# A change to a kernel

A Trainium2 kernel in Tile for eight cores. Each change is traced through the code before it is run; then its result is given, and at the end why.

## The inputs

From the reference program:

~~~python
D_MODEL = 2048
BATCH = 1
SEQ = 256
DEPTH = 1
CHUNK = 64
D_PLE = 256
FOX_HEAD_DIM = 64
FOX_WIDTH = D_MODEL // 2
FOX_HEADS = FOX_WIDTH // FOX_HEAD_DIM
Q_BLOCK = 128
SSD_HEAD_DIM = 64
SSD_WIDTH = D_MODEL // 2
SSD_HEADS = SSD_WIDTH // SSD_HEAD_DIM
SSD_GROUPS = 2
SSD_STATE = 128
SSD_CONV = 4
SSD_CONV_DIM = SSD_WIDTH + 2 * SSD_GROUPS * SSD_STATE
MIX_WIDTH = FOX_WIDTH + SSD_WIDTH
IN_SPLITS = [
    FOX_WIDTH,
    FOX_WIDTH,
    FOX_WIDTH,
    FOX_HEADS,
    SSD_WIDTH,
    SSD_GROUPS * SSD_STATE,
    SSD_GROUPS * SSD_STATE,
    SSD_WIDTH,
    SSD_HEADS,
]
IN_COLS = int(sum(IN_SPLITS))
D_FF = 5632
FFN_CONV = 3
EPS = 1e-6
kernel_name = "hybrid_fox_ssd_convffn_ple"
_drawn_inputs = setup_float32
def setup_float32(seed: int = 0) -> dict:
    key = jax.random.key(0)
    ks = jax.random.split(key, 24)
    f32 = jnp.float32
    def nrm(k, shape, scale):
        return jax.random.normal(k, shape, f32) * scale
    def gain(k, shape):
        return 1.0 + 0.05 * jax.random.normal(k, shape, f32)
    dt0 = jnp.exp(jax.random.uniform(ks[8], (DEPTH, SSD_HEADS), f32,
                                     np.log(1e-3).astype(np.float32), np.log(1e-1).astype(np.float32)))
    dt_bias = dt0 + jnp.log(-jnp.expm1(-dt0))
    return {
        "x": jax.random.normal(ks[0], (BATCH, SEQ, D_MODEL), f32),
        "p": jax.random.normal(ks[1], (DEPTH, BATCH, SEQ, D_PLE), f32),
        "mix_norm_w": gain(ks[2], (DEPTH, D_MODEL)),
        "w_in": nrm(ks[3], (DEPTH, D_MODEL, IN_COLS), D_MODEL ** -0.5),
        "fox_forget_bias": jax.random.uniform(ks[4], (DEPTH, FOX_HEADS), f32, 1.0, 4.0),
        "ssd_conv_w": nrm(ks[5], (DEPTH, SSD_CONV, SSD_CONV_DIM), SSD_CONV ** -0.5),
        "ssd_conv_b": nrm(ks[6], (DEPTH, SSD_CONV_DIM), 0.02),
        "ssd_dt_bias": dt_bias,
        "ssd_A_log": jnp.log(jax.random.uniform(ks[7], (DEPTH, SSD_HEADS), f32, 1.0, 16.0)),
        "ssd_D": gain(ks[9], (DEPTH, SSD_HEADS)),
        "ssd_norm_w": gain(ks[10], (DEPTH, SSD_WIDTH)),
        "w_out": nrm(ks[11], (DEPTH, MIX_WIDTH, D_MODEL), MIX_WIDTH ** -0.5),
        "ffn_norm_w": gain(ks[12], (DEPTH, D_MODEL)),
        "w_gate_up": nrm(ks[13], (DEPTH, D_MODEL, 2 * D_FF), D_MODEL ** -0.5),
        "ffn_conv_w": nrm(ks[14], (DEPTH, FFN_CONV, D_FF), FFN_CONV ** -0.5),
        "ffn_conv_b": nrm(ks[15], (DEPTH, D_FF), 0.02),
        "w_down": nrm(ks[16], (DEPTH, D_FF, D_MODEL), D_FF ** -0.5),
        "ple_norm_w": gain(ks[17], (DEPTH, D_MODEL)),
        "w_ple_gate": nrm(ks[18], (DEPTH, D_MODEL, D_MODEL), D_MODEL ** -0.5),
        "w_ple_proj": nrm(ks[19], (DEPTH, D_PLE, D_MODEL), D_PLE ** -0.5),
        "final_norm_w": gain(ks[20], (D_MODEL,)),
    }
def setup_float32(seed=0):
    import zlib
    import numpy as np
    out = dict(_drawn_inputs(seed))
    spreads = {}
    factors = {'ssd_conv_b': 3.428, 'ffn_conv_b': 6.964, 'ple_norm_w': 8.0}
    for name, (base, spread) in spreads.items():
        noise = np.random.default_rng([zlib.crc32(name.encode()), seed]).standard_normal(out[name].shape)
        drawn = base * np.exp(spread * noise) if base else spread * noise
        out[name] = __import__('jax').numpy.asarray(drawn.astype(out[name].dtype))
    for name, factor in factors.items():
        out[name] = (out[name] * factor).astype(out[name].dtype)
    return out
def setup_inputs():
    return {k: jnp.asarray(v).astype(jnp.bfloat16) for k, v in setup_float32(0).items()}
~~~

## The kernel

This version passes the check below. Parts that the changes do not touch are left out, as marked.

~~~python
from contextlib import ExitStack
from concourse import mybir
import concourse.bass as bass
ALU = mybir.AluOpType
AF = mybir.ActivationFunctionType
AX = mybir.AxisListType
AXES = ("core_a", "core_b", "hbm")
EPS = 1e-6
NEG = -1e30
DEPTH = 5
CS = (0, 128, 384)
def input_shard_spec():
    return {
        "fox_forget_bias": (None, AXES),
        "ssd_dt_bias": (None, AXES),
        "ssd_A_log": (None, AXES),
        "ssd_D": (None, AXES),
# ... lines 18 to 20 left out
        "ffn_conv_w": (None, None, AXES),
        "ffn_conv_b": (None, AXES),
# ... lines 23 to 34 left out
def kernel(tc, ins, outs):
    nc = tc.nc
    bf = mybir.dt.bfloat16
    f32 = mybir.dt.float32
    out = outs[0]
# ... lines 40 to 45 stand in the diff
            tc.psum_pool(name="mm", bufs=5) as PM, tc.psum_pool(name="mx", bufs=3) as PX, ExitStack() as es:
        ee = ExitStack()
        E = ee.enter_context(tc.sbuf_pool(name="early", bufs=1))
        win = ins["w_in"][0].rearrange("(k p) c -> p k c", p=128)
# ... lines 50 to 58 stand in the diff
            G.affine_select(out=c[:], in_=c[:], pattern=pattern, compare_op=op, fill=fill, base=0,
                            channel_multiplier=cm)
            return c
        idb = const("idb", bf, 0.0, 1.0, [[-1, 128]], 1, ALU.not_equal)
# ... lines 63 to 67 left out
        cbz = W.tile([128, 512], bf, name="cbz")
        V.memset(cbz[:], 0.0)
        on_h = W.tile([128, 128], bf, name="on_h")
        V.memset(on_h[:], 0.5)
        hp = W.tile([128, 4, 2], bf, name="hp")
        cvr = E.tile([4, 512], bf, name="cvr")
        pr2 = W.tile([5, 128], bf, name="pr2")
        G.dma_start(out=pr2[4:5, :], in_=ins["ssd_norm_w"][0:1, :])
        G.dma_start(out=pr2[0:2, :], in_=ins["ffn_norm_w"][0].rearrange("(a b) -> a b", b=128))
        G.dma_start(out=pr2[2:4, :], in_=ins["ple_norm_w"][0].rearrange("(a b) -> a b", b=128))
# ... lines 78 to 110 stand in the diff
            if len(chain) >= DEPTH:
                tc.add_manual_dep(d.ins, chain[-DEPTH].ins.name,
                                  mybir.DependencyInfo(mybir.DependencyClass.Sync, mybir.DependencyReason.DATA), reason="prefetch depth")
            chain.append(d)
        wo = W.tile([128, 16, 256], bf, name="wo")
        wov = ins["w_out"][0].rearrange("(k p) c -> p k c", p=128)
# ... lines 117 to 119 left out
        wguv = ins["w_gate_up"][0].rearrange("(k p) c -> p k c", p=128)
        for a, b in ((0, 384), (384, 704)):
            for g in range(2):
                for c in range(0, 16, 2):
                    wload(wgu[:, c:c + 2, g, a:b], wguv[:, c:c + 2, bass.ds(pid * 704 + (g * 5632 + a), b - a)])
        wd = W.tile([128, 8, 6, 256], bf, name="wd")
        V.memset(wd[64:128, :, 5, :], 0.0)
        wdv = ins["w_down"][0].rearrange("(r q) c -> r q c", q=704)
# ... lines 128 to 132 left out
        wload(pt[:], ins["p"][0, 0].rearrange("(t p) d -> p t d", p=128))
        wpp = W.tile([128, 2, 256], bf, name="wpp")
        wload(wpp[:], ins["w_ple_proj"][0].rearrange("(k p) c -> p k c", p=128))
        fnb = W.tile([128, 256], bf, name="fnb")
        wload(fnb[:], ins["final_norm_w"][:].partition_broadcast(128))
# ... lines 138 to 142 left out
        V.memset(onf[:], 1.0)
        oc2 = W.tile([128, 1], bf, name="oc2")
        V.memset(oc2[:], 1.0 / 2048)
        oc4 = W.tile([128, 1], bf, name="oc4")
# ... lines 147 to 153 stand in the diff
        es.enter_context(tc.manual_schedule(engines={mybir.EngineType.PE, mybir.EngineType.DVE, mybir.EngineType.Activation,
                                             mybir.EngineType.Pool}))
        def warm(n):
            ps = PM.tile([128, 512], f32, name="pm")
            for i in range(n):
# ... lines 159 to 168 stand in the diff
        rsb = W.tile([128, 2, 128], f32, name="rsb")
        junk = E.tile([128, 2048], bf, name="junk")
        def xprep(t):
            tsl = slice(t * 128, t * 128 + 128)
            for g in range(4):
                ps = PM.tile([128, 4, 128], bf, name="pm")
                for k in range(4):
                    kk = 4 * g + k
                    T.transpose(ps[:, k, :], xt[:, t, kk * 128:(kk + 1) * 128], idb[:])
                V.tensor_tensor(out=hT[:, 4 * g:4 * g + 4, tsl], in0=ps[:],
                                in1=mixw[:, 4 * g:4 * g + 4].unsqueeze(2).to_broadcast([128, 4, 128]), op=ALU.mult)
            S.activation(junk[:], xt[:, t, :], AF.Square, accum_out=ssq[:, t:t + 1])
            V.tensor_scalar(ssq[:, t:t + 1], ssq[:, t:t + 1], 1.0 / 2048, EPS, ALU.mult, ALU.add)
            G.tensor_tensor(out=rsc[:, t:t + 1], in0=ssq[:, t:t + 1], in1=mhalf[:], op=ALU.pow)
        def xstat(t):
            ps = PX.tile([128, 128], f32, name="px")
            T.matmul(ps[:], rsc[:, t:t + 1].to_broadcast([128, 128]), idf[:], start=True, stop=True)
            S.copy(rsb[:, t, :], ps[:])
        def rs(t, n):
            return rsb[:, t, :].unsqueeze(1).to_broadcast([128, n, 128])
        z4 = W.tile([128, 2, 4], f32, name="z4")
        sp = W.tile([128, 2, 4], f32, name="sp")
        e4 = W.tile([128, 2, 4], f32, name="e4")
# ... lines 192 to 205 stand in the diff
            S.activation(Ah[:], hp[:, 2, :], AF.Exp)
            S.activation(e4[:], e4[:], AF.Ln, bias=1.0)
        def gates_b():
            V.scalar_tensor_tensor(sp[:], z4[:], 0.0, e4[:], ALU.max, ALU.add)
# ... lines 210 to 222 stand in the diff
            V.tensor_copy(cvc[:], ps[:])
            for i in range(3):
                for k in range(4):
                    V.tensor_scalar(cdg[:, i, k, :], idb[:], cvc[:, i, k:k + 1], 0.5, ALU.mult, ALU.mult)
# ... lines 227 to 266 stand in the diff
        def bcol(ap):
            return ap.to_broadcast([128, 128])
        pes = {}
        def fox_a(t, hook=None):
            nk = t + 1
            sc = PX.tile([128, 2, 256], f32, name="px")
            for h in range(2):
                if h and hook:
                    hook()
                T.matmul(sc[:, h, 0:128 * nk], qT[:, h, t * 128:t * 128 + 128], kT[:, 0:128 * nk], start=True, stop=False)
# ... lines 277 to 280 left out
                T.matmul(sc[:, h, t * 128:t * 128 + 128], idb[:], mkq[:], start=False, stop=True)
            nm = K2.tile([128, 2], f32, name="nm")
            V.tensor_reduce(nm[:], sc[:, :, 0:128 * nk], AX.X, ALU.max, negate=True)
            pe = K2.tile([128, 2, 256], bf, name="pe")
            sm = K2.tile([128, 2], f32, name="sm")
            for h in range(2):
                S.activation(pe[:, h, 0:128 * nk], sc[:, h, 0:128 * nk], AF.Exp, bias=nm[:, h:h + 1],
                             accum_out=sm[:, h:h + 1])
            V.reciprocal(sm[:], sm[:])
            for h in range(2):
                V.tensor_scalar(pe[:, h, 0:128 * nk], pe[:, h, 0:128 * nk], sm[:, h:h + 1], None, ALU.mult)
            pes[t] = pe
        def fox_t(t):
            nk, pe = t + 1, pes[t]
            pT = PX.tile([128, 2, 2, 128], bf, name="px")
            for h in range(2):
                for b in range(nk):
                    T.transpose(pT[:, h, b, :], pe[:, h, b * 128:(b + 1) * 128], idb[:])
            pes[t] = pT
        def fox_v(t):
            nk, pT = t + 1, pes[t]
            pTs = K1.tile([128, 2, 2, 128], bf, name="pTs")
            V.tensor_copy(pTs[:, :, 0:nk, :], pT[:, :, 0:nk, :])
            yp = PX.tile([128, 128], f32, name="px")
            for h in range(2):
                for b in range(nk):
                    T.matmul(yp[:], vn[:, b, 64 * h:64 * h + 128], pTs[:, h, b, :], start=(h == 0 and b == 0),
                             stop=(h == 1 and b == nk - 1))
            S.copy(pay[t][:, 0:128], yp[:])
        def conv(t):
            tsl = slice(t * 128, t * 128 + 128)
            cv = PX.tile([128, 3, 128], f32, name="px")
            for i in range(3):
                for k in range(4):
                    T.matmul(cv[:, i, :], cdg[:, i, k, :], uc[:, i, t * 128 + k:t * 128 + k + 128], start=(k == 0), stop=False)
                T.matmul(cv[:, i, :], cbz[:, CS[i]:CS[i] + 128], on_h[:], start=False, stop=True)
            th = K2.tile([128, 3, 128], f32, name="th")
            S.activation(th[:], cv[:], AF.Tanh)
            V.scalar_tensor_tensor(xbc[:, :, tsl], th[:], 1.0, cv[:], ALU.add, ALU.mult)
        sst = ({}, {})
        def decay(t):
            ab = PX.tile([128, 4, 128], f32, name="px")
            for h in range(2):
                T.matmul(ab[:, h, :], bcol(dA[:, t, h:h + 1]), tri[:], start=True, stop=False)
                T.matmul(ab[:, h, :], idb[:], mkl[:], start=False, stop=True)
                if t == 1:
                    T.matmul(ab[:, 2 + h, :], bcol(dA[:, t, h:h + 1]), tri[:], start=True, stop=True)
            cl = PX.tile([128, 2, 2], f32, name="px")
            T.matmul(cl[:, 0, :], tri[:], dA[:, t, :], start=True, stop=True)
            if t == 1:
                T.matmul(cl[:, 1, :], sgt[:], dA[:, 0, :], start=True, stop=True)
            na = K2.tile([128, 2, 2], f32, name="na")
            V.tensor_scalar(na[:, 0, :], cl[:, 0, :], -1.0, None, ALU.mult)
            if t == 1:
                V.tensor_copy(na[:, 1, :], cl[:, 1, :])
            de = K1.tile([128, 4, 128], f32, name="de")
            for h in range(2):
                S.activation(de[:, h, :], ab[:, h, :], AF.Exp, bias=na[:, 0, h:h + 1])
                if t == 1:
                    S.activation(de[:, 2 + h, :], ab[:, 2 + h, :], AF.Exp, bias=na[:, 1, h:h + 1])
            sst[t]['de'] = de
# ... lines 342 to 349 stand in the diff
            de = sst[t]['de']
            gp = PX.tile([128, 2, 128], f32, name="px")
            T.matmul(gp[:, 0, :], xbc[:, 1, tsl], xbc[:, 2, tsl], start=True, stop=True)
            if t == 1:
                T.matmul(gp[:, 1, :], xbc[:, 1, 0:128], xbc[:, 2, tsl], start=True, stop=True)
            xp = PX.tile([128, 128], bf, name="px")
            T.transpose(xp[:], xbc[:, 0, tsl], idb[:])
            V.tensor_copy(ends(xn[:, t, :]), xp[:].rearrange("p (a b) -> p a b", a=2))
            wm = K1.tile([128, 4, 128], bf, name="wm")
            for h in range(2):
                V.scalar_tensor_tensor(wm[:, h, :], de[:, h, :], sp[:, t, 2 + h:3 + h], gp[:, 0, :], ALU.mult, ALU.mult)
                if t == 1:
                    V.scalar_tensor_tensor(wm[:, 2 + h, :], de[:, 2 + h, :], sp[:, 0, 2 + h:3 + h], gp[:, 1, :],
                                           ALU.mult, ALU.mult)
            sst[t]['wm'] = wm
        def ssd_b(t):
            tsl = slice(t * 128, t * 128 + 128)
            tz, wm = sst[t]['tz'], sst[t]['wm']
            yp = PX.tile([128, 128], f32, name="px")
            T.matmul(yp[:], ddg[:], xbc[:, 0, tsl], start=True, stop=False)
            for h in range(2):
                hs = slice(64 * h, 64 * h + 128)
                if t == 1:
# ... lines 373 to 379 stand in the diff
            sst[t]['sq'] = sq
        def ssd_c(t):
            ss = PX.tile([128, 1], f32, name="px")
            T.matmul(ss[:], sst[t]['sq'][:], oc1[:], start=True, stop=True)
            V.tensor_scalar(pay[t].f[:, 128:129], ss[:], EPS / 8, None, ALU.add)
        def gather(dst, src, t):
            with tc.collective(replica_groups=groups, shared_outs=[dst.f[:]], sems=1, stream="s%d" % t) as cc:
                (recv,) = cc.sems
                inc = cc.remote_dma_broadcast_einops(dst.f[:], src.f[:], remote_sem=recv, repeat="R p f -> S p R f")
                cc.wait_inc(recv, inc, acquire=[dst.f[:]])
        def fold(out, v):
            a = K2.tile([128, 4], f32, name="fa")
            G.tensor_tensor(out=a[:], in0=v[:, 0:4], in1=v[:, 4:8], op=ALU.add)
            b = K2.tile([128, 2], f32, name="fb")
            G.tensor_tensor(out=b[:], in0=a[:, 0:2], in1=a[:, 2:4], op=ALU.add)
            G.tensor_tensor(out=out, in0=b[:, 0:1], in1=b[:, 1:2], op=ALU.add)
        def rstd_col(ev, late=False):
            st = K2.tile([128, 1], f32, name="st")
            (V.tensor_reduce if late else fold)(st[:], ev.f[:, :, 128:129].rearrange("p r o -> p (r o)"),
                                                *((AX.X, ALU.add) if late else ()))
            G.tensor_tensor(out=st[:], in0=st[:], in1=mhalf[:], op=ALU.pow)
            return st
        def rstd_bc(st, name):
            ps = PX.tile([128, 128], f32, name="px")
            T.matmul(ps[:], bcol(st[:]), idf[:], start=True, stop=True)
# ... lines 405 to 419 stand in the diff
        def pay_b(dst, sqs, col, scale=1.0):
            ss = PX.tile([128, 1], f32, name="px")
            for i, q in enumerate(sqs):
                T.matmul(ss[:], q, col, start=(i == 0), stop=(i == len(sqs) - 1))
            V.tensor_scalar(dst, ss[:], scale * EPS / 8, None, ALU.add)
        def out_proj(t, st):
            tsl = slice(t * 128, t * 128 + 128)
            sq = K2.tile([128, 2, 128], bf, name="sqx")
            for j in range(2):
                ps = PM.tile([128, 2, 128], f32, name="pm")
                js = slice(128 * j, 128 * j + 128)
                for k in range(8):
                    T.matmul(ps[:, 1, :], wo[:, 8 + k, js], yev[t][:, k, 128:256], start=(k == 0), stop=(k == 7))
                for k in range(8):
                    T.matmul(ps[:, 0, :], wo[:, k, js], yev[t][:, k, 0:128], start=(k == 0), stop=False)
                T.matmul(ps[:, 0, :], idb[:], xoT[:, j, tsl], start=False, stop=True)
                if j == 0:
                    r = rstd_bc(st, "rs1")
                tm = K2.tile([128, 128], f32, name="tm")
                V.tensor_tensor(out=tm[:], in0=ps[:, 1, :], in1=r[:], op=ALU.mult)
                V.tensor_tensor(out=x1[:, j, tsl], in0=ps[:, 0, :], in1=tm[:], op=ALU.add)
# ... lines 441 to 447 stand in the diff
                n = 128 if i < 5 else 64
                T.transpose(ps[0:n, i, :], fcr[:, i * 128:i * 128 + n], idb[0:4, 0:4])
            V.tensor_scalar(fcc[:, 0:5, :], ps[:, 0:5, :], 0.5, None, ALU.mult)
            V.tensor_scalar(fcc[0:64, 5, :], ps[0:64, 5, :], 0.5, None, ALU.mult)
        def tail_weights():
            for g in range(2):
                V.tensor_copy(wtl[:, :, 64 * g:64 * g + 64], wgu[:, :, g, 640:704])
        def gate_up(t, g, hooks={}):
            def h(k):
                return hev[t][:, k // 2, (k % 2) * 128:(k % 2) * 128 + 128]
            gsl = slice(2 + t * 128, 130 + t * 128)
            tl = (3 * g, 3 * g + 1, 3 * g + 2)
            nu = 3 - g
            ps = PM.tile([128, 4, 128], f32, name="pm")
            for i, m in enumerate(tl):
                for k in range(16):
                    w = wgu[:, k, 0, m * 128:m * 128 + 128] if m < 5 else wtl[:, k, :]
                    T.matmul(ps[:, i, :], w, h(k), start=(k == 0), stop=(k == 15))
                if i in hooks:
                    hooks[i]()
            if g == 0:
                self_r[t] = rstd_bc(self_r[t], "rs2")
# ... lines 470 to 477 left out
            pu = PM.tile([128, 4, 128], f32, name="pm")
# ... lines 479 to 483 left out
            for i, m in enumerate(tl):
                n = 128 if m < 5 else 64
                o = t * 128
                S.activation(cv[0:n, i, :], gs[0:n, m, o + 2:o + 130], AF.Identity, bias=fcc[0:n, m, 3:4],
                             scale=fcc[0:n, m, 2:3])
# ... lines 489 to 500 left out
        def gather_act(t, g):
            with tc.collective(replica_groups=groups, shared_outs=[aev[t][g][:]], sems=1, stream="a%d" % g) as cc:
                (recv,) = cc.sems
                inc = cc.remote_dma_broadcast_einops(aev[t][g][:], act[t][:, g, :, :].rearrange("p i f -> p (i f)"),
                                                     remote_sem=recv, repeat="R p f -> S p R f")
                cc.wait_inc(recv, inc, acquire=[aev[t][g][:]])
        hp2 = VF(W.tile([128, 129], f32, name="hp2"))
        hpj = [VF(W.tile([128, 64 + j], f32, name="hpj%d" % j)) for j in range(2)]
        def down(t, j, hooks={}):
            tsl = slice(t * 128, t * 128 + 128)
            ps = PM.tile([128, 128], f32, name="pm")
            n = 0
            for g in range(2):
                for r in range(8):
                    for i in range(3):
# ... lines 516 to 518 left out
                        if n in hooks:
                            hooks[n]()
            V.tensor_tensor(out=x2[t][:, j, :], in0=ps[:], in1=x1[:, j, tsl], op=ALU.add)
        def x2_tok(t):
            ps = PX.tile([128, 256], f32, name="px")
# ... lines 524 to 530 stand in the diff
            for j in range(2):
                for t in range(2):
                    T.transpose(ps[:, j, t * 128:t * 128 + 128], pt[:, t, j * 128:j * 128 + 128], idb[:])
            V.tensor_copy(pT[:], ps[:])
        def ple_proj_b():
            for t in range(2):
                ps = PX.tile([128, 256], f32, name="px")
                for j in range(2):
                    T.matmul(ps[:], pT[:, j, t * 128:t * 128 + 128], wpp[:, j, :], start=(j == 0), stop=(j == 1))
                V.tensor_scalar(pjh[:, t, :], ps[:], 0.5, None, ALU.mult)
        pay4 = [VF(W.tile([128, 129], f32, name="pay4%d" % t)) for t in range(2)]
        def ple(t, hooks={}):
# ... lines 543 to 545 left out
            V.tensor_reduce(st[:], sv.rearrange("p r o -> p (r o)"), AX.X, ALU.add)
            G.tensor_tensor(out=st[:], in0=st[:], in1=mhalf[:], op=ALU.pow)
            pc = [PM.tile([128, 128], f32, name="pm") for c in range(2)]
            n = 0
            for j in range(2):
                for c in range(2):
                    for r in range(8):
# ... lines 553 to 556 left out
                        if n in hooks:
                            hooks[n]()
            th = K1.tile([128, 256], f32, name="thp")
            x3 = K1.tile([128, 256], f32, name="x3")
            sq = K2.tile([128, 256], bf, name="sq4")
            cs = [slice(0, 128), slice(128, 256)]
            for c in range(2):
                S.activation(th[:, cs[c]], pc[c][:], AF.Tanh, scale=st[:])
            for c in range(2):
                V.scalar_tensor_tensor(th[:, cs[c]], th[:, cs[c]], 1.0, pjh[:, t, cs[c]], ALU.add, ALU.mult)
                V.tensor_tensor(out=x3[:, cs[c]], in0=th[:, cs[c]], in1=x2n[t][:, cs[c]], op=ALU.add)
                S.activation(sq[:, cs[c]], x3[:, cs[c]], AF.Square, accum_out=ss[:, c:c + 1])
            V.tensor_scalar(ss[:, 0:1], ss[:, 0:1], 1.0 / 2048, EPS / 8, ALU.mult, ALU.add)
            V.tensor_tensor(out=pay4[t][:, 0:256], in0=x3[:], in1=fnb[:], op=ALU.mult)
            V.tensor_scalar(pay4[t].f[:, 128:129], ss[:, 1:2], 1.0 / 2048, ss[:, 0:1], ALU.mult, ALU.add)
        def final(t):
            st = rstd_col(oev[t], late=True)
            ov = out[0].rearrange("(t p) (r d) -> p t r d", p=128, r=8)
            V.tensor_scalar(oev[t][:, 0:4, 0:256], oev[t][:, 0:4, 0:256], st[:], None, ALU.mult)
            S.activation(oev[t][:, 4:6, 0:256], oev[t][:, 4:6, 0:256], AF.Copy, scale=st[:])
            V.tensor_scalar(oev[t][:, 6:8, 0:256], oev[t][:, 6:8, 0:256], st[:], None, ALU.mult)
# ... lines 578 to 628 stand in the diff
        hev.append(VF(L.tile([128, 8, 129], f32, name="hev1")))
        act = [L.tile([128, 2, 3, 128], bf, name="act%d" % t) for t in range(2)]
        for t in range(2):
            G.memset(act[t][64:128, 1, 2, :], 0.0)
        aev = [[L.tile([128, 8, 384], bf, name="aev%d%d" % (t, g)) for g in range(2)] for t in range(2)]
        x2 = [L.tile([128, 2, 128], f32, name="x2%d" % t) for t in range(2)]
        sq2 = L.tile([128, 2, 2, 128], bf, name="sq2")
        x2n = [L.tile([128, 256], f32, name="x2n%d" % t) for t in range(2)]
# ... lines 637 to 656 stand in the diff
        gather_act(1, 0)
        ple_proj_a()
        gate_up(1, 1)
        gather_act(1, 1)
        ple_proj_b()
        down(0, 0)
        pay_a(hp2[:, 0:128], sq2[:, 0, 0, :], x2[0][:, 0, :], plw, 0)
        down(0, 1)
        pay_a(hp2[:, 128:256], sq2[:, 0, 1, :], x2[0][:, 1, :], plw, 1)
        down(1, 0, {16: lambda: pay_b(hp2.f[:, 128:129], [sq2[:, 0, 0, :], sq2[:, 0, 1, :]], oc4[:], 4.0),
                    32: lambda: x2_tok(0)})
        gather(pev0, hp2, 0)
        pay_a(hpj[0][:, 0:128], sq2[:, 1, 0, :], x2[1][:, 0, :], plw, 0)
        gather(pevj[0], hpj[0], 1)
        down(1, 1)
        pay_a(hpj[1][:, 0:128], sq2[:, 1, 1, :], x2[1][:, 1, :], plw, 1)
        ple(0, {8: lambda: pay_b(hpj[1].f[:, 64:65], [sq2[:, 1, 0, :], sq2[:, 1, 1, :]], oc4[:], 4.0)})
        gather(pevj[1], hpj[1], 2)
        x2_tok(1)
        gather(oev[0], pay4[0], 0)
        ple(1)
        gather(oev[1], pay4[1], 1)
        final(0)
        final(1)
~~~

## The check

Each version is built for the chip and then run in the instruction-level simulator with its race detector on. The run must end, and the outputs must be finite and agree with the reference within bounds. A version can fail by a data race, a semaphore race, a deadlock, NaN or inf, wrong values, a read of memory that it has not written, or a refusal by the build. The simulator fills memory that was never written with NaN and refuses most reads of bytes that still belong to an earlier tile. Tile gives a tile its slot at its first write; tiles of one tag take their slots in the order in which the code first writes them, while other ready work may be reordered; a deadlock over slots is found when the kernel is built. The race detector takes semaphore waits and drains, with what follows from them, as order. Queue order serves between TensorE's matmuls and transposes, except in the row-tile case below; on another engine it does not order a compute instruction's write after an earlier compute instruction's read, whatever the distance. It also counts as data races, when nothing orders them, two engines on one PSUM bank and 32-partition quadrant, reads included; two matmuls from different row tiles of one tiling mode into one bank and quadrant; and two Pool instructions in which different Q7 cores both read or both write the same 16 partitions, the cores being counted from each operand's start partition. A wait on an engine's compute instruction covers its earlier compute instructions. Most reads of SBUF or PSUM bytes last written under another tensor's name are refused, padding included.

## Change 1, to the kernel above

~~~diff
--- before.py
+++ after.py
@@ -40,6 +40,13 @@
     V, S, G, T = nc.vector, nc.scalar, nc.gpsimd, nc.tensor
     pid = nc.partition_id()
     grp = pid // 4
+    lane = pid & 3
+    slot_a = lane * (1 - grp) * 2
+    slot_a1 = slot_a + grp * 3 + 1
+    slot_b = lane * 2
+    rot = (pid + 1) & 3
+    src = pid // 2
+    srcr = (src + 3) & 3
     groups = [list(range(8))]
     with tc.sbuf_pool(name="w", bufs=1) as W, tc.sbuf_pool(name="wk", bufs=2) as K2, \
             tc.sbuf_pool(name="wk1", bufs=1) as K1, \
@@ -50,9 +57,10 @@
         xv = ins["x"][0].rearrange("(t p) d -> p t d", p=128)
         xt = E.tile([128, 2, 2048], bf, name="xt")
         nc.sync.dma_start(out=xt[:, 0, :], in_=xv[:, 0, :])
-        pr = W.tile([16, 128], bf, name="pr")
-        S.dma_start(out=pr[:], in_=ins["mix_norm_w"][0].rearrange("(a b) -> a b", b=128))
-        wfd = E.tile([128, 16, 4], bf, name="wfd")
+        pr = W.tile([18, 128], bf, name="pr")
+        S.dma_start(out=pr[0:16, :], in_=ins["mix_norm_w"][0].rearrange("(a b) -> a b", b=128))
+        wfd = E.tile([128, 2, 32], bf, name="wfd")
+        xo = W.tile([128, 2, 256], bf, name="xo")
         def const(name, dt, base, fill, pattern, cm, op):
             c = W.tile([128, 128], dt, name=name)
             G.memset(c[:], base)
@@ -78,33 +86,29 @@
         fcr = E.tile([4, 768], bf, name="fcr")
         cw = ins["ssd_conv_w"][0]
         cb = ins["ssd_conv_b"]
-        offs = {
-            "xs": pid * 128 + 3088, "B": grp * 128 + 4112, "C": grp * 128 + 4368,
-            "z": pid * 128 + 4624, "k": pid * 128 + 1024, "q": pid * 128, "v": pid * 128 + 2048,
-        }
-        wi = {}
-        for n in ("xs", "B", "C", "z", "k", "q", "v"):
-            wi[n] = E.tile([128, 16, 128], bf, name="wi_" + n)
-            nc.sync.dma_start(out=wi[n][:], in_=win[:, :, bass.ds(offs[n], 128)])
-            if n == "xs":
-                nc.sync.dma_start(out=wfd[:, :, 0:2], in_=win[:, :, bass.ds(pid * 2 + 3072, 2)])
-                nc.sync.dma_start(out=wfd[:, :, 2:4], in_=win[:, :, bass.ds(pid * 2 + 5648, 2)])
-                for i, p in enumerate(("fox_forget_bias", "ssd_dt_bias")):
-                    nc.sync.dma_start(out=hp[:, i, :], in_=ins[p][0].partition_broadcast(128))
-                nc.sync.dma_start(out=xt[:, 1, :], in_=xv[:, 1, :])
-            elif n == "B":
-                for i, p in enumerate(("ssd_A_log", "ssd_D")):
-                    nc.sync.dma_start(out=hp[:, 2 + i, :], in_=ins[p][0].partition_broadcast(128))
-                for a, m, o in ((0, 128, pid * 128), (128, 384, grp * 128 + 1024)):
-                    nc.sync.dma_start(out=cvr[:, a:a + m], in_=cw[:, bass.ds(o, m)])
-            elif n == "C":
-                for a, m, o in ((0, 128, pid * 128), (128, 384, grp * 128 + 1024)):
-                    nc.sync.dma_start(out=cbz[0:1, a:a + m], in_=cb[:, bass.ds(o, m)])
-            elif n == "k":
-                nc.sync.dma_start(out=fcr[0:3, 0:704], in_=ins["ffn_conv_w"][0])
-                nc.sync.dma_start(out=fcr[3:4, 0:704], in_=ins["ffn_conv_b"][0:1, :])
-        xo = W.tile([128, 2, 256], bf, name="xo")
+        wi = [E.tile([128, 16, 256], bf, name="wi%d" % i) for i in range(3)]
+        offs = (pid * 256 + 3088, pid * 256, rot * 256 + grp * (4624 - 2048) + 2048)
+        def wi_load(i, a, b):
+            nc.sync.dma_start(out=wi[i][:, a:b, :], in_=win[:, a:b, bass.ds(offs[i], 256)])
+        wi_load(0, 0, 8)
         nc.sync.dma_start(out=xo[:], in_=xv[:, :, bass.ds(pid * 256, 256)])
+        nc.sync.dma_start(out=pr[16:18, :], in_=ins["mix_norm_w"][0, bass.ds(pid * 256, 256)].rearrange("(a b) -> a b", b=128))
+        wrow = ins["w_in"][0, bass.ds(pid * 256, 256), :].rearrange("(k p) c -> p k c", p=128)
+        nc.sync.dma_start(out=wfd[:, :, 0:16], in_=wrow[:, :, 3072:3088])
+        nc.sync.dma_start(out=wfd[:, :, 16:32], in_=wrow[:, :, 5648:5664])
+        nc.sync.dma_start(out=xt[:, 1, :], in_=xv[:, 1, :])
+        wi_load(0, 8, 16)
+        for i, p in enumerate(("fox_forget_bias", "ssd_dt_bias", "ssd_A_log", "ssd_D")):
+            nc.sync.dma_start(out=hp[:, i, :], in_=ins[p][0].partition_broadcast(128))
+        wi_load(1, 0, 8)
+        for a, m, o in ((0, 128, pid * 128), (128, 384, grp * 128 + 1024)):
+            nc.sync.dma_start(out=cvr[:, a:a + m], in_=cw[:, bass.ds(o, m)])
+            nc.sync.dma_start(out=cbz[0:1, a:a + m], in_=cb[:, bass.ds(o, m)])
+        wi_load(1, 8, 16)
+        wi_load(2, 0, 8)
+        wi_load(2, 8, 16)
+        nc.sync.dma_start(out=fcr[0:3, 0:704], in_=ins["ffn_conv_w"][0])
+        nc.sync.dma_start(out=fcr[3:4, 0:704], in_=ins["ffn_conv_b"][0:1, :])
         chain = []
         def wload(out, in_):
             d = nc.sync.dma_start(out=out, in_=in_)
@@ -147,7 +151,7 @@
         V.memset(oc4[:], 4.0 / 2048)
         oc1 = W.tile([128, 1], bf, name="oc1")
         V.memset(oc1[:], 1.0 / 1024)
-        uc = W.tile([128, 3, 259], bf, name="uc")
+        uc = E.tile([128, 3, 259], bf, name="uc")
         V.memset(uc[:, :, 0:3], 0.0)
         gs = W.tile([128, 6, 258], bf, name="gs")
         V.memset(gs[:], 0.0)
@@ -159,10 +163,15 @@
                 T.matmul(ps[:], wrm[:, 0:128], wrm[:], start=True, stop=True)
         warm(7)
         prT = W.tile([128, 32], f32, name="prT")
-        ps = PX.tile([128, 32], bf, name="px")
-        T.transpose(ps[:, 0:16], pr[:], idb[0:16, 0:16])
-        V.tensor_copy(prT[:, 0:16], ps[:, 0:16])
-        mixw, ffw, plw, sdw = prT[:, 0:16], prT[:, 16:18], prT[:, 18:20], prT[:, 20:21]
+        mixw, mixo, ffw, plw, sdw = prT[:, 0:16], prT[:, 16:18], prT[:, 18:20], prT[:, 20:22], prT[:, 22:23]
+        def mix_cols():
+            ps = PX.tile([128, 32], bf, name="px")
+            T.transpose(ps[:, 0:16], pr[0:16, :], idb[0:16, 0:16])
+            V.tensor_copy(prT[:, 0:16], ps[:, 0:16])
+        def mixo_cols():
+            ps = PX.tile([128, 32], bf, name="px")
+            T.transpose(ps[:, 0:18], pr[:], idb[0:18, 0:18])
+            V.tensor_copy(mixo, ps[:, 16:18])
         ssq = W.tile([128, 2], f32, name="ssq")
         rsc = W.tile([128, 2], f32, name="rsc")
         hT = E.tile([128, 16, 256], bf, name="hT")
@@ -192,14 +201,36 @@
         dA = W.tile([128, 2, 2], f32, name="dA")
         Ah = W.tile([128, 2], f32, name="Ah")
         hb = hp[:, 0:2, :].rearrange("p a b -> p (a b)")
-        pg = PX.tile([128, 2, 4], f32, name="px")
-        def gates_mm(t):
-            for k in range(16):
-                T.matmul(pg[:, t, :], hT[:, k, t * 128:t * 128 + 128], wfd[:, k, :], start=(k == 0), stop=(k == 15))
+        xoT = W.tile([128, 2, 256], bf, name="xoT")
+        wfs = E.tile([128, 2, 32], bf, name="wfs")
+        sF = E.tile([128, 8, 2, 4], f32, name="sF")
+        rxF = E.tile([128, 8, 8], f32, name="rxF")
+        z8 = W.tile([128, 2, 4], f32, name="z8")
+        def alltoall(dst, src, stream):
+            with tc.collective(replica_groups=groups, shared_outs=[dst], sems=1, stream=stream) as cc:
+                (recv,) = cc.sems
+                inc = cc.remote_dma_broadcast_einops(dst, src, remote_sem=recv, rearrange="R P S F -> S P R F")
+                cc.wait_inc(recv, inc, acquire=[dst])
+        def gates_mm():
+            mixo_cols()
+            ps = PX.tile([128, 2, 256], bf, name="px")
+            for j in range(2):
+                for t in range(2):
+                    T.transpose(ps[:, j, t * 128:t * 128 + 128], xo[:, t, j * 128:j * 128 + 128], idb[:])
+            S.copy(xoT[:], ps[:])
+            V.tensor_tensor(out=wfs[:], in0=wfd[:], in1=mixo.unsqueeze(2).to_broadcast([128, 2, 32]), op=ALU.mult)
+            pf = PX.tile([128, 2, 32], f32, name="px")
+            for t in range(2):
+                for j in range(2):
+                    T.matmul(pf[:, t, :], xoT[:, j, t * 128:t * 128 + 128], wfs[:, j, :], start=(j == 0), stop=(j == 1))
+            for c in (0, 2):
+                V.tensor_copy(sF[:, :, :, c:c + 2].rearrange("p d t c -> p t d c"),
+                              pf[:, :, 8 * c:8 * c + 16].rearrange("p t (d c) -> p t d c", c=2))
+            alltoall(rxF[:], sF[:].rearrange("p d t c -> p d (t c)"), "f")
         def gates_a():
-            ps = pg
+            V.tensor_reduce(z8[:].rearrange("p t c -> p (t c)"), rxF[:].rearrange("p r f -> p f r"), AX.X, ALU.add)
             for t in range(2):
-                V.scalar_tensor_tensor(z4[:, t, :], ps[:, t, :], rsc[:, t:t + 1], hb, ALU.mult, ALU.add)
+                V.scalar_tensor_tensor(z4[:, t, :], z8[:, t, :], rsc[:, t:t + 1], hb, ALU.mult, ALU.add)
             V.tensor_scalar(z4[:, :, 0:2], z4[:, :, 0:2], -1.0, None, ALU.mult)
             V.scalar_tensor_tensor(e4[:], z4[:], -1.0, z4[:], ALU.mult, ALU.max)
             S.activation(e4[:], e4[:], AF.Exp, scale=-1.0)
@@ -210,13 +241,13 @@
             for t in range(2):
                 V.scalar_tensor_tensor(dA[:, t, :], sp[:, t, 2:4], -1.0, Ah[:], ALU.mult, ALU.mult)
         cvc = W.tile([128, 3, 4], f32, name="cvc")
-        cdg = W.tile([128, 3, 4, 128], bf, name="cdg")
+        cdg = E.tile([128, 3, 4, 128], bf, name="cdg")
         dcl = W.tile([128, 1], f32, name="dcl")
-        ddg = W.tile([128, 128], bf, name="ddg")
+        ddg = E.tile([128, 128], bf, name="ddg")
         def ssd_params():
             ps = PX.tile([128, 32], bf, name="px")
             T.transpose(ps[:, 0:5], pr2[:], idb[0:5, 0:5])
-            V.tensor_copy(prT[:, 16:21], ps[:, 0:5])
+            V.tensor_copy(prT[:, 18:23], ps[:, 0:5])
             ps = PX.tile([128, 3, 4], bf, name="px")
             for i in range(3):
                 T.transpose(ps[:, i, :], cvr[:, CS[i]:CS[i] + 128], idb[0:4, 0:4])
@@ -227,40 +258,63 @@
             V.tensor_copy(dcl[0:64, :], hp[0:64, 3, 0:1])
             V.tensor_copy(dcl[64:128, :], hp[64:128, 3, 1:2])
             V.tensor_scalar(ddg[:], idb[:], dcl[:], None, ALU.mult)
-        qT = W.tile([128, 2, 256], bf, name="qT")
+        qT = E.tile([128, 2, 256], bf, name="qT")
         V.memset(qT[:], 0.0)
-        kT = W.tile([128, 256], bf, name="kT")
-        vn = W.tile([128, 2, 192], bf, name="vn")
+        kT = E.tile([128, 256], bf, name="kT")
+        vn = E.tile([128, 2, 192], bf, name="vn")
         V.memset(vn[:, :, 64:128], 0.0)
-        zh = W.tile([128, 256], f32, name="zh")
+        zT = E.tile([128, 256], bf, name="zT")
+        vT = E.tile([128, 256], bf, name="vT")
         def ends(ap):
             return ap.rearrange("p (a b) -> p a b", a=3)[:, 0:3:2, :]
-        def proj(n, t, mid=None):
-            tsl = slice(t * 128, t * 128 + 128)
-            ps = PM.tile([128, 128], f32, name="pm")
-            for k in range(16):
-                a, b = wi[n][:, k, :], hT[:, k, tsl]
-                if n == "v":
-                    a, b = b, a
-                T.matmul(ps[:], a, b, start=(k == 0), stop=(k == 15))
-            if mid:
-                mid(t)
-            if n in ("xs", "B", "C"):
-                V.tensor_tensor(out=uc[:, ("xs", "B", "C").index(n), 3 + t * 128:131 + t * 128], in0=ps[:],
-                                in1=rsb[:, t, :], op=ALU.mult)
-            elif n == "z":
-                V.scalar_tensor_tensor(zh[:, tsl], ps[:], 0.5, rsb[:, t, :], ALU.mult, ALU.mult)
-            elif n == "k":
-                V.tensor_tensor(out=kT[:, tsl], in0=ps[:], in1=rsb[:, t, :], op=ALU.mult)
-            elif n == "q":
-                for h in range(2):
-                    hs = slice(64 * h, 64 * h + 64)
-                    V.scalar_tensor_tensor(qT[hs, h, tsl], ps[hs, :], 0.125, rsb[hs, t, :], ALU.mult, ALU.mult)
-            else:
-                V.tensor_scalar(ends(vn[:, t, :]), ps[:].rearrange("p (a b) -> p a b", a=2), rsc[:, t:t + 1], None,
-                                ALU.mult)
-        xbc = W.tile([128, 3, 256], bf, name="xbc")
-        xn = W.tile([128, 2, 192], bf, name="xn")
+        sA = xt[:].rearrange("p t d -> p (t d)")[:, 0:3584].rearrange("p (s f) -> p s f", s=14)
+        sB = junk[:].rearrange("p (s f) -> p s f", s=8)
+        rxA = E.tile([128, 8, 256], bf, name="rxA")
+        rxB = E.tile([128, 8, 256], bf, name="rxB")
+        def rs2(n):
+            return rsb[:].rearrange("p t f -> p (t f)").unsqueeze(1).to_broadcast([128, n, 256])
+        pA = []
+        def proj_a(t, e, ks=(0, 16)):
+            if not pA:
+                pA.append(PM.tile([128, 2, 256], f32, name="pm"))
+            for k in range(*ks):
+                T.matmul(pA[0][:, e, t * 128:t * 128 + 128], wi[0][:, k, e * 128:e * 128 + 128],
+                         hT[:, k, t * 128:t * 128 + 128], start=(k == 0), stop=(k == 15))
+        def send_a():
+            xc = E.tile([128, 2, 256], bf, name="xc")
+            V.tensor_tensor(out=xc[:], in0=pA[0][:], in1=rs2(2), op=ALU.mult)
+            for e, o in ((0, slot_a), (1, slot_a1)):
+                V.tensor_copy(sA[:, bass.ds(o, 4), :], xc[:, e:e + 1, :].to_broadcast([128, 4, 256]))
+            alltoall(rxA[:], sA[:, 0:8, :], "xa")
+        def recv_a():
+            V.tensor_copy(uc[:, 0:1, 3:259], rxA[:, bass.ds(src, 1), :])
+            V.tensor_copy(uc[:, 1:3, 3:259], rxA[:, 4:6, :])
+        def proj_b(i, hooks={}):
+            ps = PM.tile([128, 2, 256], f32, name="pm")
+            n = 0
+            for e in range(2):
+                for k in range(16):
+                    T.matmul(ps[:, e, :], wi[i][:, k, e * 128:e * 128 + 128], hT[:, k, :], start=(k == 0), stop=(k == 15))
+                    n += 1
+                    if n in hooks:
+                        hooks[n]()
+                V.tensor_tensor(out=sB[:, bass.ds((slot_b if i == 1 else rot * 2) + e, 1), :],
+                                in0=ps[:, e:e + 1, :], in1=rs2(1), op=ALU.mult)
+        def recv_b():
+            for h in range(2):
+                hs = slice(64 * h, 64 * h + 64)
+                V.tensor_scalar(qT[hs, h:h + 1, :], rxB[hs, bass.ds(src, 1), :], 0.125, None, ALU.mult)
+            V.tensor_copy(kT[:].unsqueeze(1), rxB[:, bass.ds(src + 4, 1), :])
+            S.copy(zT[:].unsqueeze(1), rxB[:, bass.ds(srcr + 4, 1), :])
+            S.copy(vT[:].unsqueeze(1), rxB[:, bass.ds(srcr, 1), :])
+        def v_tok():
+            ps = PX.tile([128, 2, 128], bf, name="px")
+            for t in range(2):
+                T.transpose(ps[:, t, :], vT[:, t * 128:t * 128 + 128], idb[:])
+            for t in range(2):
+                V.tensor_copy(ends(vn[:, t, :]), ps[:, t, :].rearrange("p (a b) -> p a b", a=2))
+        xbc = E.tile([128, 3, 256], bf, name="xbc")
+        xn = E.tile([128, 2, 192], bf, name="xn")
         V.memset(xn[:, :, 64:128], 0.0)
         pay = [VF(W.tile([128, 129], f32, name="pay%d" % t)) for t in range(2)]
         yev = [VF(W.tile([128, 8, 129], f32, name="yev%d" % t)) for t in range(2)]
@@ -342,8 +396,8 @@
         def zgate(t):
             tsl = slice(t * 128, t * 128 + 128)
             tz = K2.tile([128, 128], f32, name="tz")
-            S.activation(tz[:], zh[:, tsl], AF.Tanh)
-            V.scalar_tensor_tensor(tz[:], tz[:], 1.0, zh[:, tsl], ALU.add, ALU.mult)
+            S.activation(tz[:], zT[:, tsl], AF.Tanh, scale=0.5)
+            V.scalar_tensor_tensor(tz[:], tz[:], 1.0, zT[:, tsl], ALU.add, ALU.mult)
             sst[t]['tz'] = tz
         def ssd_a(t):
             tsl = slice(t * 128, t * 128 + 128)
@@ -373,7 +427,7 @@
                     T.matmul(yp[:], xn[:, 0, hs], wm[:, 2 + h, :], start=False, stop=False)
                 T.matmul(yp[:], xn[:, t, hs], wm[:, h, :], start=False, stop=(h == 1))
             yg = K2.tile([128, 128], f32, name="yg")
-            V.tensor_tensor(out=yg[:], in0=yp[:], in1=tz[:], op=ALU.mult)
+            V.scalar_tensor_tensor(yg[:], yp[:], 0.5, tz[:], ALU.mult, ALU.mult)
             sq = K2.tile([128, 128], bf, name="sqy")
             S.activation(sq[:], yg[:], AF.Square)
             V.tensor_scalar(pay[t][:, 128:256], yg[:], sdw, None, ALU.mult)
@@ -405,15 +459,8 @@
             r = K2.tile([128, 128], f32, name=name)
             S.copy(r[:], ps[:])
             return r
-        xoT = W.tile([128, 2, 256], bf, name="xoT")
         x1 = W.tile([128, 2, 256], f32, name="x1")
         hp1 = [VF(W.tile([128, 129], f32, name="hp1%d" % t)) for t in range(2)]
-        def xres():
-            ps = PX.tile([128, 2, 256], bf, name="px")
-            for j in range(2):
-                for t in range(2):
-                    T.transpose(ps[:, j, t * 128:t * 128 + 128], xo[:, t, j * 128:j * 128 + 128], idb[:])
-            V.tensor_copy(xoT[:], ps[:])
         def pay_a(dst, sq, x, w, j):
             V.tensor_scalar(dst, x, w[:, j:j + 1], None, ALU.mult)
             S.activation(sq, x, AF.Square)
@@ -441,7 +488,6 @@
                 pay_a(hp1[t][:, 128 * j:128 * j + 128], sq[:, j, :], x1[:, j, tsl], ffw, j)
             return lambda: pay_b(hp1[t].f[:, 128:129], [sq[:, 0, :], sq[:, 1, :]], oc2[:])
         fcc = W.tile([128, 6, 4], f32, name="fcc")
-        wtl = W.tile([128, 16, 128], bf, name="wtl")
         def ffn_params():
             ps = PX.tile([128, 6, 4], bf, name="px")
             for i in range(6):
@@ -524,7 +570,6 @@
             for j in range(2):
                 T.transpose(ps[:, j * 128:j * 128 + 128], x2[t][:, j, :], idf[:])
             S.copy(x2n[t][:], ps[:])
-        pjh = W.tile([128, 2, 256], f32, name="pjh")
         pT = W.tile([128, 2, 256], bf, name="pT2")
         def ple_proj_a():
             ps = PX.tile([128, 2, 256], bf, name="px")
@@ -578,51 +623,50 @@
             nc.sync.dma_start(out=ov[:, t, 0:4, :], in_=oev[t][:, 0:4, 0:256])
             nc.sync.dma_start(out=ov[:, t, 4:8, :], in_=oev[t][:, 4:8, 0:256])
         hev = [VF(W.tile([128, 8, 129], f32, name="hev0"))]
+        mix_cols()
         xprep(0)
+        warm(2)
+        proj_a(0, 0, (0, 8))
+        gates_mm()
+        proj_a(0, 0, (8, 16))
+        proj_a(0, 1)
+        xprep(1)
+        xstat(0)
         warm(4)
-        proj("xs", 0, xstat)
-        warm(4)
-        xprep(1)
-        gates_mm(0)
-        warm(4)
-        proj("B", 0)
-        gates_mm(1)
-        proj("xs", 1, xstat)
+        proj_a(1, 0)
+        xstat(1)
+        proj_a(1, 1)
+        send_a()
         gates_a()
         ssd_params()
-        proj("C", 0)
-        gates_b()
+        proj_b(1, {16: gates_b})
         decay(0)
+        recv_a()
         conv(0)
-        proj("z", 0)
-        ssd_a(0)
+        proj_b(2, {8: lambda: (ssd_a(0), conv(1)), 24: lambda: (decay(1), ffn_params())})
+        alltoall(rxB[:], sB, "xb")
+        ssd_a(1)
+        warm(12)
+        recv_b()
         zgate(0)
-        proj("B", 1)
+        fox_a(0)
+        v_tok()
         ssd_b(0)
-        proj("k", 0)
+        fox_a(1)
         ssd_c(0)
-        proj("C", 1)
-        proj("q", 0)
-        conv(1)
-        fox_a(0)
-        proj("z", 1)
-        proj("v", 0)
         fox_t(0)
         fox_v(0)
         gather(yev[0], pay[0], 0)
-        xres()
-        proj("k", 1)
         zgate(1)
-        proj("q", 1)
-        ffn_params()
-        fin0 = out_proj(0, rstd_col(yev[0]))
-        proj("v", 1)
-        fin0()
+        ssd_b(1)
+        fox_t(1)
+        ssd_c(1)
+        fox_v(1)
+        gather(yev[1], pay[1], 1)
+        warm(8)
+        out_proj(0, rstd_col(yev[0]))()
         gather(hev[0], hp1[0], 0)
-        decay(1)
-        ssd_a(1)
-        fox_a(1)
-        ssd_b(1)
+        out_proj(1, rstd_col(yev[1]))()
         self_r[0] = rstd_col(hev[0])
         ee.close()
         L = es.enter_context(tc.sbuf_pool(name="late", bufs=1, reuse_waits="tile"))
@@ -637,20 +681,17 @@
         pev0 = yev[0]
         pevj = [VF(L.tile([128, 8, 64 + j], f32, name="pevj%d" % j)) for j in range(2)]
         oev = hev
+        pjh = L.tile([128, 2, 256], f32, name="pjh")
+        wtl = L.tile([128, 16, 128], bf, name="wtl")
         wpg = L.tile([128, 16, 256], bf, name="wpg")
         wpgv = ins["w_ple_gate"][0].rearrange("(k p) c -> p k c", p=128)
         for h in range(8):
             wload(wpg[:, 2 * h:2 * h + 2, :], wpgv[:, 2 * h:2 * h + 2, :])
-        def mix_end():
-            fox_v(1)
-            gather(yev[1], pay[1], 1)
-        gate_up(0, 0, {0: lambda: (ssd_c(1), fox_t(1)), 1: mix_end})
-        st1 = rstd_col(yev[1])
+        gather(hev[1], hp1[1], 1)
+        gate_up(0, 0)
         gather_act(0, 0)
-        fin1 = out_proj(1, st1)
         tail_weights()
-        gate_up(0, 1, {2: fin1})
-        gather(hev[1], hp1[1], 1)
+        gate_up(0, 1)
         self_r[1] = rstd_col(hev[1])
         gather_act(0, 1)
         gate_up(1, 0)
~~~

### Trace

1. Hunks in order.
 - Scalars `lane`, `slot_a`, `slot_a1`, `slot_b`, `rot`, `src`, `srcr` are added.
 - `pr` grows to 18 rows, `wfd` becomes [128,2,32], and `xo` moves up.
 - The loads become three 256-column blocks `wi[0..2]`, plus row slices for the gates.
 - `uc`, `cdg`, `ddg`, `qT`, `kT`, `vn`, `xbc`, `xn` move from W to E.
 - `prT` columns shift, and `mix_cols`/`mixo_cols` are added.
 - Gates become partial sums with an all-to-all on stream "f".
 - `proj` is replaced by `proj_a`, `send_a`, `recv_a`, `proj_b`, `recv_b`, `v_tok`, with send buffers `sA` (view of `xt`) and `sB` (view of `junk`), receive buffers `rxA` and `rxB`, and streams "xa" and "xb".
 - `zgate` and `yg` move the factor 0.5.
 - `xres` goes; `wtl` and `pjh` move to the late pool.
 - The main sequence is reordered: `ssd_a(1)`, `ssd_b(0)`, both `out_proj`, `gather(hev[1])`.

2. Column blocks. `pid * 256 + 3088` gives cores 0–3 the xs columns 3088–4111, core 4 B (4112), core 5 C (4368), and cores 6 and 7 z columns that `recv_a` never takes. `offs[1]` gives q to cores 0–3 and k to 4–7. `offs[2]` is 2048 + 256·rot (v) for `grp` 0 and 4624 + 256·rot (z) for `grp` 1. All are inside the matrix.

3. Do the "xa" slots reach the right cores?
 - Core 0: `slot_a`=0, `slot_a1`=1, so e=0 fills slots 0–3, then e=1 overwrites 1–4. Destination 0 gets e0 and destination 1 gets e1.
 - Core 3: slots 6–9, then 7–10, so destination 6 gets e0 and 7 gets e1.
 - Core 4: 0–3, then 4–7, so group 0 goes to cores 0–3 and group 1 to 4–7.
 - A bound taken term by term is 6+3+1+4 = 14, the length of `sA`.
 - `recv_a` reads `rxA[src]`, `src`=pid//2, and `rxA[4:6]`. These agree.
 - Slots that are not filled hold x from the DMAs, under the same tile `xt`, so nothing unwritten is sent.

4. The "xb" slots. Core 0 writes slots 0,1 (q) and 2,3 (v, rot=1); core 3 writes 6,7 and 0,1. Destination 5 has src=2: q comes from core 2, k from 6, and v from the core with rot=2, which is core 1 = `srcr` = (2+3)&3; z comes from core 5. This matches `recv_b`. The remaining slots of `sB` hold Square outputs of `junk`, which are finite.

5. The gates. `pr[16:18]` holds this core's 256 norm weights, so `mixo[p,j]` is weight 128j+p, matching `wfd[p,k]` and `xoT[p,j]`. `pf[:, t, 0:16]` splits as (d c), c=2, into `sF[:, d, t, 0:2]`; columns 16–31 go to 2:4. The two copies fill all of `sF`. `rxF` is summed over r into f = 4t+c, and `hb` is ordered forget, dt. The two accumulation groups of `pf` follow one another, so their starts do not disturb an open group.

6. `prT`: `pr2` rows are ffn 0–1, ple 2–3, ssd 4, written to 18:23, and the slices `ffw` 18:20, `plw` 20:22, `sdw` 22:23 follow. `zgate` gives z(1+tanh(z/2)), and `yg` multiplies by 0.5, the same silu as before. q is scaled by 0.125 exactly after rounding. `yg` has one PSUM operand only.

7. PSUM tags. `pA` is 2 KiB, one bank, held from `proj_a(0, 0, (0, 8))` to `send_a`. In between, `xprep(1)` makes four "pm" tiles and `warm(4)` one, with bufs=5. Could `warm` lack a slot? Slots come from a free pool, and `xprep`'s tiles are freed by their `V.tensor_tensor`, so a slot comes back. In `pA`, the start for (t=0,e=1) comes after (0,0) has taken k=15, so the clearing of bits hits no open group.

8. Space. Moves out of W (about 10 KiB plus `wtl` 4 and `pjh` 2) roughly offset E's growth. By the printed tiles, late, about 54 KiB, stays under E, about 66 KiB. The full total cannot be formed.

9. Now the single-buffered K1 tags under the new order. `tc.sbuf_pool(name="wk1", bufs=1) as K1` holds `de`, `wm`, `pTs`. For `de`: `decay(0)` writes it, `ssd_a(0)` reads it at hook 8 of `proj_b(2)`, and `decay(1)` comes at hook 24. The last reader of `de`(0) precedes the second write in the code, so that tag is sound.

10. For `wm`: `wm = K1.tile([128, 4, 128], bf, name="wm")` is in `ssd_a`, and the diff leaves it alone. Its reader is `ssd_b`: `T.matmul(yp[:], xn[:, t, hs], wm[:, h, :], ...)`.
 - The old sequence was `ssd_a(0)`, `zgate(0)`, `proj("B", 1)`, `ssd_b(0)`, and much later `ssd_a(1)`.
 - The new one is `ssd_a(0)` at hook 8, then `alltoall(rxB...)`, `ssd_a(1)`, `warm(12)`, `recv_b()`, `zgate(0)`, `fox_a(0)`, `v_tok()`, and only then `ssd_b(0)`.
 - So `wm`(1) is first written while `wm`(0) still has its readers ahead. With one slot, `wm`(1) waits for the release of `wm`(0), and that waits for the matmuls of `ssd_b(0)`.

11. Can those matmuls run while the Vector write waits? `tc.manual_schedule(engines={PE, DVE, Activation, Pool})` stands over this part, and by its name keeps each engine in code order.
 - Vector stops at `V.scalar_tensor_tensor(wm[:, h, :], ...)` of `ssd_a(1)`. Behind it on Vector are the `qT` and `kT` writes of `recv_b`.
 - TensorE passes the `gp` and `xp` work of `ssd_a(1)` and `warm(12)`, then reaches `fox_a(0)`, whose first matmul reads `qT` and `kT`.
 - `ssd_b(0)` is behind that on TensorE.
 - The cycle is: `wm`(1) write → release of `wm`(0) → `ssd_b(0)` → `fox_a(0)` → `recv_b` on Vector → `wm`(1) write.
 - The Trainium skill does not say how such an order would be relaxed. Only a Vector stream that let `recv_b` pass the blocked write would escape.

12. Other double-buffered tags: `tz` is written by `zgate(0)`, then by `zgate(1)` after `ssd_b(0)`; `pe` holds two tiles in two slots; `pT`(1) holds one "px" slot while `ssd_c(1)` takes another. None adds a second cycle.

13. The late moves. `tail_weights()` fills `wtl` before `gate_up(0, 1)` uses it for m=5, and `ple_proj_b` fills `pjh` before `ple(0)`. Both names exist before those calls. `gather(hev[1], hp1[1], 1)` keeps the s1 order yev, hev, pevj, oev.

14. Weighing. The routing, the gates and the arithmetic check out. The slot of `wm` is met first: one buffer, a second tile first written before the first tile's only reader, and a Vector-to-TensorE chain that closes the loop. That does not depend on timing, and the build should find it as a slot deadlock. The remaining doubt is whether ready Vector work may overtake the blocked write. The forecast is a deadlock.

Verdict before the run: it deadlocks (chance of passing: 14 in 100).

### Result

The version deadlocked.

~~~text
concourse.bass_interp.DeadlockException: Deadlock detected!
Tile wm_695 (needed by I-696, InstTensorScalarPtr from kernel.py::414) is waiting for a slot of tag 'wm' (without tag= or offset=, a tile's tag is its name) of pool 'wk1' (bufs=1); all of that tag's slots are held by wm_609.
If the tiles on a line above must be live at the same time, raise bufs= for their tag or give some of them another tag.
Core 0, ins I-697, InstTensorScalarPtr from kernel.py::416 deadlocked waiting for instruction I-696, InstTensorScalarPtr from kernel.py::414 to start in instruction I-697
Core 0, ins I-698, InstTensorScalarPtr from kernel.py::414 deadlocked waiting for instruction I-696, InstTensorScalarPtr from kernel.py::414 to start in instruction I-698
Core 0, ins I-698, InstTensorScalarPtr from kernel.py::414 deadlocked waiting for instruction I-697, InstTensorScalarPtr from kernel.py::416 to start in instruction I-698
Core 0, ins I-699, InstTensorScalarPtr from kernel.py::416 deadlocked waiting for instruction I-698, InstTensorScalarPtr from kernel.py::414 to start in instruction I-699
Core 0, ins I-699, InstTensorScalarPtr from kernel.py::416 deadlocked waiting for instruction I-697, InstTensorScalarPtr from kernel.py::416 to start in instruction I-699
Core 0, ins I-713, InstTensorScalarPtr from kernel.py::306 deadlocked waiting for instruction I-699, InstTensorScalarPtr from kernel.py::416 to start in instruction I-713
Core 0, ins I-714, InstTensorScalarPtr from kernel.py::306 deadlocked waiting for instruction I-713, InstTensorScalarPtr from kernel.py::306 to start in instruction I-714
Core 0, ins I-715, InstTensorCopy from kernel.py::307 deadlocked waiting for instruction I-714, InstTensorScalarPtr from kernel.py::306 to start in instruction I-715
Core 0, ins I-720, InstTensorScalarPtr from kernel.py::400 deadlocked waiting for instruction I-715, InstTensorCopy from kernel.py::307 to start in instruction I-720
Core 0, ins I-722, InstMatmult from concourse/kernels/
~~~

## Trying a fix

Steps 10 and 11 found it: `wm_695` is the tile of `ssd_a(1)`, `wm_609` that of `ssd_a(0)`, and `wk1` has bufs=1. `ssd_b(0)` must precede the second first write; moving `ssd_a(1)` behind it needs no further SBUF.

~~~diff
--- before.py
+++ after.py
@@ -646,5 +646,4 @@
         proj_b(2, {8: lambda: (ssd_a(0), conv(1)), 24: lambda: (decay(1), ffn_params())})
         alltoall(rxB[:], sB, "xb")
-        ssd_a(1)
         warm(12)
         recv_b()
@@ -653,4 +652,5 @@
         v_tok()
         ssd_b(0)
+        ssd_a(1)
         fox_a(1)
         ssd_c(0)
~~~

The matmuls of `ssd_b(0)` now stand before the second `wm` write and need nothing behind it, so the slot comes free. `de` of `decay(1)` keeps its one slot until `ssd_a(1)`, with no third `de`. `gp` and `xp` are short-lived "px" tiles beside `sc` and `yp`. No space is added. The remaining doubt is a second fault in the new exchanges or in the total of SBUF, which the deadlock may have hidden. Chance of passing: 75 in 100.

The patched version passed the check.

The run confirms that the new order frees the slot and that no second fault was hidden; the patched version was not run on a chip. The patch cures the fault. It gives up placing `ssd_a(1)` in the wait for the "xb" exchange. The cause's "must precede the second first write" is too strong: the code shows that a second buffer or a tag per chunk for `wm`, at some SBUF cost, would also break the cycle.

## Why change 1 failed

A tile's first write waits until a slot of its tag is free, and the slot is freed after the last use of the tile that holds it. Where `tc.manual_schedule` holds the engines to code order, that use must not depend, through data or queue order, on work that stands behind the blocked write on its engine. The `wm` line itself is unchanged. In the passing kernel the call order protected it: `ssd_b(0)` stood well before `ssd_a(1)`, so one buffer was enough.

On a chip. The build stops while the instructions are being ordered, so no program exists and nothing reaches a chip.

The trace in hindsight. The forecast was right. Steps 10 and 11 decided it, and both hold on the `wm` cycle. Step 9's list of the K1 tags leaves out `thp` and `x3`, which `ple` makes. Step 12 puts "px" among the double-buffered tags, but PX has `bufs=3`. Step 11 left open whether `recv_b` could pass the blocked write. The message settles this: I-713 waits for I-699 to start. That step's reading of `tc.manual_schedule` went "by its name" and proved correct for Vector. Step 8 could not form the full space total; the patched version, which adds no tile, was built and passed, so the space suffices. Its pass also supports the routing, gate and arithmetic conclusions of steps 2 to 6, and step 12's view that the other tags bring no second cycle.

To carry over. When a change under `tc.manual_schedule` moves a later chunk's producer ahead of an earlier chunk's reader, check each tag they share for more tiles in use at once than its bufs; with bufs=1 two are enough. Follow the code order of every engine on the path from the blocked first write to the use that frees the slot.
